# A change to a kernel

A Trainium2 kernel in raw Bass. Each change is traced through the code before it is run; then its result is given, and at the end why.

## The inputs

From the reference program:

~~~python
D_MODEL = 1024
BATCH = 1
SEQ = 512
DEPTH = 2
CHUNK = 64
N_META = 16
N_MIXERS = 2
D_FF = 4 * D_MODEL
EPS = 1e-6
M_HEADS = 8
M_DQK = D_MODEL // (2 * M_HEADS)
M_DV = D_MODEL // M_HEADS
M_QK = M_HEADS * M_DQK
M_V = M_HEADS * M_DV
M_IN = 2 * M_QK + 2 * M_V + 2 * M_HEADS
M_CHUNK = 64
A_HEADS = 8
A_DH = D_MODEL // (2 * A_HEADS)
A_DV = 2 * A_DH
Q_BLOCK = 128
SUBLN_EPS = 1e-5
N_MLSTM = (DEPTH + 1) // 2
N_DIFF = DEPTH // 2
kernel_name = "hybrid_mlstm_diffattn_stream_encoder"
_drawn_inputs = setup_inputs
def setup_inputs(seed: int = 0) -> dict:
    key = jax.random.key(seed)
    ks = jax.random.split(key, 16)
    nrm = jax.random.normal
    f32 = jnp.float32
    x = nrm(ks[0], (BATCH, SEQ, D_MODEL), f32)
    meta_tokens = nrm(ks[1], (N_META, D_MODEL), f32)
    norm_gains = 1.0 + 0.02 * nrm(ks[2], (DEPTH, 2, D_MODEL), f32)
    mlstm_w_in = nrm(ks[3], (N_MLSTM, D_MODEL, M_IN), f32) * D_MODEL ** -0.5
    ig_bias = 0.1 * nrm(ks[4], (N_MLSTM, M_HEADS), f32)
    fg_bias = jnp.linspace(3.0, 6.0, M_HEADS, dtype=f32)[None, :] + 0.1 * nrm(ks[5], (N_MLSTM, M_HEADS), f32)
    mlstm_b_gate = jnp.concatenate([ig_bias, fg_bias], axis=-1)
    mlstm_head_gain = 1.0 + 0.02 * nrm(ks[6], (N_MLSTM, M_V), f32)
    mlstm_w_out = nrm(ks[7], (N_MLSTM, M_V, D_MODEL), f32) * M_V ** -0.5
    diff_w_in = nrm(ks[8], (N_DIFF, D_MODEL, 3 * D_MODEL), f32) * D_MODEL ** -0.5
    diff_lambda = 0.1 * nrm(ks[9], (N_DIFF, 4, A_DH), f32)
    diff_head_gain = 1.0 + 0.02 * nrm(ks[10], (N_DIFF, A_HEADS * A_DV), f32)
    diff_w_out = nrm(ks[11], (N_DIFF, A_HEADS * A_DV, D_MODEL), f32) * (A_HEADS * A_DV) ** -0.5
    mlp_w_up = nrm(ks[12], (DEPTH, D_MODEL, D_FF), f32) * D_MODEL ** -0.5
    mlp_w_down = nrm(ks[13], (DEPTH, D_FF, D_MODEL), f32) * D_FF ** -0.5
    final_gain = 1.0 + 0.02 * nrm(ks[14], (D_MODEL,), f32)
    return {"x": x, "meta_tokens": meta_tokens, "norm_gains": norm_gains,
            "mlstm_w_in": mlstm_w_in, "mlstm_b_gate": mlstm_b_gate,
            "mlstm_head_gain": mlstm_head_gain, "mlstm_w_out": mlstm_w_out,
            "diff_w_in": diff_w_in, "diff_lambda": diff_lambda,
            "diff_head_gain": diff_head_gain, "diff_w_out": diff_w_out,
            "mlp_w_up": mlp_w_up, "mlp_w_down": mlp_w_down, "final_gain": final_gain}
def setup_inputs(seed=0):
    import zlib
    import numpy as np
    out = dict(_drawn_inputs(seed))
    spreads = {}
    factors = {'mlstm_head_gain': 5.08, 'diff_lambda': 8.0, 'diff_head_gain': 7.245, 'final_gain': 2.853}
    for name, (base, spread) in spreads.items():
        noise = np.random.default_rng([zlib.crc32(name.encode()), seed]).standard_normal(out[name].shape)
        drawn = base * np.exp(spread * noise) if base else spread * noise
        out[name] = __import__('jax').numpy.asarray(drawn.astype(out[name].dtype))
    for name, factor in factors.items():
        out[name] = (out[name] * factor).astype(out[name].dtype)
    return out
~~~

## The kernel

This version passes the check below. Parts that the changes do not touch are left out, as marked.

~~~python
from contextlib import ExitStack
import math
import concourse.bass as bass
from concourse import mybir
ALU = mybir.AluOpType
ACT = mybir.ActivationFunctionType
AX = mybir.AxisListType
F32 = mybir.dt.float32
F32R = mybir.dt.float32r
BF16 = mybir.dt.bfloat16
ds = bass.ds
P = 128
# ... lines 13 to 19 left out
GROUPS = FF // D
# ... lines 21 to 38 left out
PAIRS = 8 * GROUPS
def is_up(i):
    return 0 <= i < PAIRS and i % 8 < 4
def crossed(i):
    return is_up(i) and i >= PLAIN
PRODUCTS = ("A11", "A12", "S2", "S3", "S1", "S4", "A22")
def pe_order():
    for i in range(PAIRS):
# ... lines 47 to 49 left out
DONE = counted(pe_order())
READY = counted((i, e) for i in range(PAIRS) for e in (("A1", "S23", "S14", "A22") if crossed(i) else (0, 1)))
PLAINS = counted((i, m) for i in range(PAIRS) if not crossed(i) for m in range(2))
RANK = counted(i for i in range(PAIRS) if crossed(i))
N_DONE, N_READY, N_PLAIN, N_CROSSED = (len(x) for x in (DONE, READY, PLAINS, RANK))
SUMS = {"C11": 1, "U2": 2, "U3": 3, "C22": 4, "U4": 5, "C12": 6, "C21": 7}
FREED = {"A12": "C11", "S2": "U2", "S3": "U3", "S1": "U4", "S4": "C12", "A22": "C21"}
SLOT = {"A11": 0, "A12": 1, "S2": 2, "S3": 3, "S1": 4, "S4": 5, "A22": 6}
FORM = {"S1": 0, "S2": 1, "S3": 2, "A22": 3}
# ... lines 59 to 98 left out
def program(nc, a, out):
    with ExitStack() as ctx:
# ... lines 101 to 119 left out
        al = new("al", [P, CB, T], F32R)
        a_end = cursor[0]
        ring_at = cursor[0]
        wh = new("wh", [P, RING, CB, P], F32R)
        wl = new("wl", [P, RING, CB, P], F32R)
        raw = new("raw", [P, RAW, CB, 2 * P])
        tbuf = new("tbuf", [P, T])
        abuf_at = cursor[0]
        abuf = new("abuf", [P, T])
        acc = new("acc", [P, T])
        rb = new("rb", [P, T])
        ident = new("ident", [P, P])
        ones_r = new("ones_r", [P, P], F32R)
        ones = ones_r[:, :].bitcast(F32)
        head_mean = new("head_mean", [P, P], F32R)
        gains = new("gains", [P, 56])
        eps_d = new("eps_d", [P, 1])
        eps_s = new("eps_s", [P, 1])
        bias_i = new("bias_i", [HEADS, 1])
        bias_f = new("bias_f", [64, 1])
        stat = new("stat", [P, 2, 8])
        lam = new("lam", [P, 8])
        ucol = new("ucol", [P, 5, HEADS])
        arena = cursor[0]
        w0 = [arena]
        xin = place("xin", [P, 4, D], F32, w0, limit)
        meta_in = place("meta_in", [NMETA, D], F32, w0, limit)
        gain_rows = place("gain_rows", [32, P], F32, w0, limit)
        more_rows = place("more_rows", [24, P], F32, w0, limit)
        w0 = [arena]
        qkf, vf0, nf = (place(n, [P, T], F32, w0, limit) for n in ("qkf", "vf0", "nf"))
        sqh, sql = (place(n, [P, T], F32R, w0, limit) for n in ("sqh", "sql"))
        dmat = place("dmat", [P, DW], F32, w0, limit)
        phi, plo = (place(n, [P, DW], F32R, w0, limit) for n in ("phi", "plo"))
        dsum_at = w0[0]
        dsum = place("dsum", [P, T], F32, w0, limit)
        dsl = place("dsl", [P, T], F32R, [dsum_at], limit)
        dsh = place("dsh", [P, T], F32R, w0, limit)
        ks, qhs, qls, vh, vl, of, mbc, nmbc = (
            [place(f"{name}{par}", shape, dt, w0, limit) for par in range(2)]
            for name, shape, dt in (("ks", [P, T], F32R), ("qhs", [P, T], F32R), ("qls", [P, T], F32R),
                                    ("vh", [P, 5, P], F32R), ("vl", [P, 5, P], F32R), ("of", [P, T], F32), ("mbc", [P, T], F32),
                                    ("nmbc", [P, T], F32)))
        w0 = [arena]
        th = place("th", [P, 4, 4, HALF], F32R, w0, limit)
        t_at = w0[0]
        tl = place("tl", [P, 4, 4, HALF], F32R, w0, limit)
        tf = place("tf", [P, 4, 4, HALF], F32, [t_at], limit)
        r0, half_at = [ring_at], w0[0]
        hi, lo, lof = [], [], []
        for half, at in ((0, r0), (1, w0)):
            hi.append(place(f"hi{half}", [P, 28, P], F32R, at, limit))
            lo_at = at[0]
            lo.append(place(f"lo{half}", [P, 28, P], F32R, at, limit))
            lof.append(place(f"lof{half}", [P, 28, P], F32, [lo_at], limit))
        u2, u3, u4 = (place(n, [P, HALF], F32, r0, ring_at + 2 * RING * CB * P * 4) for n in ("u2", "u3", "u4"))
        tb = [tbuf, place("tbuf1", [P, T], F32, w0, limit)]
        ab = [abuf, place("abuf1", [P, T], F32, w0, limit)]
        t1 = place("t1", [P, HALF], F32, w0, limit)
        yn = [place(f"yn{q}", [P, 2, T], F32, [at + 8 * P * 4], at + 20 * P * 4)
              for q, at in enumerate((ring_at, ring_at + 28 * P * 4, half_at, half_at + 28 * P * 4))]
        w0 = [a_at]
        gx, gabs, gexp, gln, glf, gone = (place(n, [64, T], F32, w0, a_end)
                                          for n in ("gx", "gabs", "gexp", "gln", "glf", "gone"))
        gi, gb, gu, gm, gnm = (place(n, [HEADS, T], F32, w0, a_end) for n in ("gi", "gb", "gu", "gm", "gnm"))
        graw = place("graw", [P, CB, 16], F32, w0, a_end)
        gwh = place("gwh", [P, CB, 40], F32R, w0, a_end)
        gwl = place("gwl", [P, CB, 40], F32R, w0, a_end)
        lamv = place("lamv", [P, 4, DQK], F32, [arena], limit)
        w0 = [arena]
        vf1 = place("vf1", [P, T], F32, w0, limit)
        qf1 = vf1
        kf1 = place("kf1", [P, T], F32, w0, limit)
        s3 = [ring_at + 3 * CB * P * 4], [ring_at + (RING + 3) * CB * P * 4]
        qm = [[place(f"qm0{c}", [P, X], F32R, s3[0], limit) for c in range(2)],
              [place(f"qm1{c}", [P, X], F32R, w0, limit) for c in range(2)]]
        qst = [[place(f"qst0{c}", [P, X], F32R, s3[1], limit) for c in range(2)],
               [place(f"qst1{c}", [P, X], F32R, w0, limit) for c in range(2)]]
        z6 = [a_at + 6 * T * 4], [a_at + (CB + 6) * T * 4]
        khm = [[place(f"khm0{c}", [P, T], F32R, z6[0], a_end) for c in range(2)],
# ... lines 200 to 213 stand in the diff
        es = [[place("e00", [P, T], F32, w0, limit), place("e01", [P, T], F32, w0, limit)],
              [tbuf, place("e11", [P, T], F32, w0, limit)]]
        zf = place("zf", [P, X], F32, w0, limit)
        sqh1 = place("sqh1", [P, X], F32R, w0, limit)
        sql1 = place("sql1", [P, X], F32R, [abuf_at + 4 * NMETA], limit)
        hg = place("hg", [P, CB, X], F32, [y_at], y_end)
        fin = place("fin", [P, 4, D], F32, [arena], limit)
        ps = ctx.enter_context(nc.psum_tensor("ps", [P, 8, 512], F32))
        gate_rows = nc.dram_tensor("gate_rows", [2 * HEADS, T], F32).ap()
        def sem(name):
            return ctx.enter_context(nc.semaphore(name))
        def sems(names):
            return [sem(n) for n in names.split()]
        raw_in = [sem(f"raw_in{i}") for i in range(RAW)]
        mrow_in = [sem(f"mrow_in{i}") for i in range(2)]
        nrow_in = [sem(f"nrow_in{i}") for i in range(2)]
        small_in, gains_in, more_in, meta_come, lamv_in, m_sent, nm_sent, out_sent = sems("small_in gains_in more_in meta_come lamv_in m_sent nm_sent out_sent")
        ones_made, consts, ident_made, gain_t, gain_rd, gw_zero, gwh_done, gw_ready = sems(
            "ones_made consts ident_made gain_t gain_rd gw_zero gwh_done gw_ready")
        x_t, hx_rd, meta_t0, hm_rd = sems("x_t hx_rd meta_t0 hm_rd")
        split_hi, split_lo, unit_done, evac = sems("split_hi split_lo unit_done evac")
        h_ready, yh_done, y_ready, sq_done, acc_done, sum_done, ln_done, rb_ready = sems(
            "h_ready yh_done y_ready sq_done acc_done sum_done ln_done rb_ready")
        sqa_done, ah_done, a_ready = sems("sqa_done ah_done a_ready")
        m_raw = [sem(f"m_raw{i}") for i in range(RAW)]
        m_hi, m_lo, s_made, m_done, c_done, m_relu, m_evac = sems("m_hi m_lo s_made m_done c_done m_relu m_evac")
        yn_done, t_made, th_done, tl_done, y2_hi, y2_lo, t1_done = sems("yn_done t_made th_done tl_done y2_hi y2_lo t1_done")
        gate_mm, gate_dve, gate_act, u_t, ucol_rd = sems("gate_mm gate_dve gate_act u_t ucol_rd")
        sq_hi, sq_lo, sq_hi1, sq_lo1 = sems("sq_hi sq_lo sq_hi1 sq_lo1")
        p_done, ph_done, vh_done, vl_done = sems("p_done ph_done vh_done vl_done")
        stack_hi, stack_lo, v_t, dexp, dready, emn_done = sems(
            "stack_hi stack_lo v_t dexp dready emn_done")
        s_done, p_ready, pv_done, den_done, num_rd, den_sq, x_rd, ssq_done, t_rd = sems(
            "s_done p_ready pv_done den_done num_rd den_sq x_rd ssq_done t_rd")
        dsum_first, dsum_done, dsh_done, dsl_done = sems("dsum_first dsum_done dsh_done dsl_done")
        lsig, w_done, hln_done, e_done, rs_rd, z_mul, zh_rd, z_ready = sems(
            "lsig w_done hln_done e_done rs_rd z_mul zh_rd z_ready")
        x_in = [sem(f"x_in{i}") for i in range(4)]
        unit_in = [sem(f"unit_in{i}") for i in range(3)]
        half_in = sem("half_in")
        qhi_done, qlo_done, khi_done, klo_done, v_t1, vt_rd1, meta_t, meta_rd = sems(
            "qhi_done qlo_done khi_done klo_done v_t1 vt_rd1 meta_t meta_rd")
        pv_done1, pv_rd1, ssq_done1, hln_done1, rs_rd1, z_mul1, zh_rd1 = sems(
            "pv_done1 pv_rd1 ssq_done1 hln_done1 rs_rd1 z_mul1 zh_rd1")
        sc_done = [sem(f"sc_done{c}") for c in range(2)]
        max_done = [sem(f"max_done{c}") for c in range(2)]
        exp_done = [sem(f"exp_done{c}") for c in range(2)]
        rden_rd, e1_rd, attn_rd, at_t, at_rd, atl_rd = sems("rden_rd e1_rd attn_rd at_t at_rd atl_rd")
        mask_base, mask_half, mask_made, qm_done, vtl_rd1, metal_rd, vm_rd1, vm_dup, meta_dup = sems(
            "mask_base mask_half mask_made qm_done vtl_rd1 metal_rd vm_rd1 vm_dup meta_dup")
        lam_dve, lam_act = sems("lam_dve lam_act")
        hg_done, fsum, fln, frs, fmul_act, fmul_dve = sems("hg_done fsum fln frs fmul_act fmul_dve")
        out_t = [sem(f"out_t{i}") for i in range(2)]
        w_in0, w_in1 = a["mlstm_w_in"][0], a["diff_w_in"][0]
        w_out0, w_out1 = a["mlstm_w_out"][0], a["diff_w_out"][0]
        def columns(w, c0, n):
            return w.rearrange("(k p) m -> p k m", p=P)[:, :, ds(c0, n)]
        def halves(t):
            return t.rearrange("p (s n) -> p s n", s=2)
        def banks(u, spans):
            b = 2 * (u % 2)
            return ps[:, b:b + 2, 0:HALF] if len(spans) == 2 else ps[:, u % 4, 0:X]
        def tokens(t, spans):
            return halves(t) if len(spans) == 2 else t[:, NMETA:T]
        def mlp_shape(layer):
            return (0, HALF) if layer == 0 else (NMETA, X // 2)
        def slots(i, m):
            return slice(20 * m, 20 * m + CB)
        def plain_bank(layer, i, m):
            k = 2 * (i % 8) + m
            if is_up(i):
                return UP_BANKS[layer][k]
            k -= 8
            if layer == 0:
                return 4 + 2 * m
            return LAST_BANKS[k] if i >= PAIRS - 4 else 4 + k % 4
        def plain_out(layer, i, m):
            b = plain_bank(layer, i, m)
            return ps[:, b:b + 2, 0:HALF] if layer == 0 else ps[:, b, 0:X]
        def last_use(i, item):
            p = i - 2
            if crossed(p):
                return DONE[p, item]
            return DONE[p, 1 if item in ("S4", "A22") else 0]
        def last_plain_use(i, m):
            p = i - 2
            if crossed(p):
                return DONE[p, "A22" if m else "A12"]
            return DONE[p, m]
        block = ctx.enter_context(nc.Block())
        @block.sync
        def _(sp):
# ... lines 306 to 343 left out
                for j in range(2):
                    load(j, columns(w, 512 + 256 * j, 256), base + 4 + 2 * j - 2)
            def mlp(layer):
                up = a["mlp_w_up"][layer]
                down = a["mlp_w_down"][layer].rearrange("(g k p) m -> g p k m", k=CB, p=P)
                for i in range(PAIRS):
                    g, j = i // 8, i % 4
                    if i < 2:
                        sp.wait_ge(split_lo, (U_OUT0, U_OUT1)[layer] + (6, 8)[i])
                    else:
                        sp.wait_ge(m_lo, layer * N_READY + READY[i - 2, "A22" if crossed(i - 2) else 1])
                    src = columns(up, g * D + 256 * j, 256) if is_up(i) else down[g, :, :, 256 * j:256 * j + 256]
                    sp.dma_start(raw[:, i % 2, :, :], src).then_inc(m_raw[i % 2], 16)
            head0(0, None)
            with sp.Fori(1, HEADS) as i:
                head0(i, i * 3 - 2)
            out_weights(w_out0, U_OUT0)
            mlp(0)
            for j in range(3):
                sp.wait_ge(m_lo, READY[PAIRS - 2 + j // 2, 1])
                sp.dma_start(raw[:, j // 2, :, P * (j % 2):P * (j % 2) + P], columns(w_in1, D * j, P)).then_inc(unit_in[j], 16)
            with sp.Fori(1, HEADS) as i:
                for j in range(3):
                    load_unit(j, columns(w_in1, i * P + D * j, P), i * 3 + (U_IN1 + j - 2))
            out_weights(w_out1, U_OUT1)
            mlp(1)
            for i in range(4):
                sp.wait_ge(fmul_act, i + 1)
                sp.wait_ge(fmul_dve, i + 1)
                sp.dma_start(out[0, P * i:P * (i + 1), :], fin[:, i, :]).then_inc(out_sent, 16)
            sp.wait_ge(out_sent, 4 * 16)
        @block.gpsimd
        def _(pool):
            nc.gpsimd.memset(ones, 1.0).then_inc(ones_made, 1)
            pool.wait_ge(ones_made, 1)
            nc.gpsimd.affine_select(out=ident[:, :], in_=ones, compare_op=ALU.is_equal, fill=0.0, base=0,
                                    pattern=[[-1, P]], channel_multiplier=1).then_inc(ident_made, 1)
            nc.gpsimd.memset(gwh[:, :, :].bitcast(F32), 0.0).then_inc(gw_zero, 1)
            nc.gpsimd.memset(gwl[:, :, :].bitcast(F32), 0.0).then_inc(gw_zero, 1)
            nc.gpsimd.memset(eps_d[:, :], EPS).then_inc(consts, 1)
            nc.gpsimd.memset(eps_s[:, :], SUBLN_EPS).then_inc(consts, 1)
            nc.gpsimd.memset(head_mean[:, :].bitcast(F32), 1.0 / P).then_inc(consts, 1)
            pool.wait_ge(consts, 3)
            for par in range(2):
                nc.gpsimd.memset(qls[par][64:128, :].bitcast(F32), 0.0).then_inc(consts, 1)
            pool.wait_ge(consts, 5)
            for c in range(1, CB):
                pool.wait_ge(sq_done, c + 1)
                wait(pool, acc_done, c if c > 1 else 0)
                nc.gpsimd.tensor_tensor(acc[:, :], abuf[:, :] if c == 1 else acc[:, :], (abuf, tbuf)[c % 2][:, :],
                                        ALU.add).then_inc(acc_done, 2 if c == 1 else 1)
            nc.gpsimd.memset(gone[:, :], 1.0).then_inc(consts, 1)
            pool.wait_ge(consts, 6)
            pool.wait_ge(gate_dve, 8)
            pool.dma_start(gate_rows[0:HEADS, :], gm[:, :]).then_inc(m_sent, 16)
            pool.wait_ge(gate_dve, 10)
            pool.dma_start(gate_rows[HEADS:2 * HEADS, :], gnm[:, :]).then_inc(nm_sent, 16)
            pool.wait_ge(m_sent, 16)
            def m_row(n, p):
                pool.dma_start(mbc[p][:, :], gate_rows[ds(n, 1), :].broadcast_to([P, T])).then_inc(mrow_in[p], 16)
            def nm_row(n, p):
                pool.dma_start(nmbc[p][:, :], gate_rows[ds(n + HEADS, 1), :].broadcast_to([P, T])).then_inc(nrow_in[p], 16)
            def step0(hd, par, pair):
                n1, n2 = hd + 1, hd + 2
                if exists(n2):
                    wait(pool, dexp, n1)
                    m_row(n2, par)
                if exists(n1):
                    pool.wait_ge(dexp, n1 + 1)
                    for c0, w in DIAG:
                        blk = dmat[0:w, c0:c0 + w]
                        last = nc.gpsimd.affine_select(out=blk, in_=blk, compare_op=ALU.is_ge, fill=0.0, base=0,
                                                       pattern=[[1, w]], channel_multiplier=-1)
                    last.then_inc(dready, 1)
                if exists(n2):
                    if isinstance(hd, int) and n2 == 0:
                        pool.wait_ge(nm_sent, 16)
                    wait(pool, x_rd, n1)
                    nm_row(n2, par)
            for hd in range(-2, HEADS):
# ... lines 424 to 430 stand in the diff
                nc.gpsimd.memset(vmeta[par][:, :].bitcast(F32), 0.0).then_inc(mask_made, 1)
            pool.wait_ge(mask_base, 1)
            nc.gpsimd.affine_select(out=qmask[0:64, :], in_=qmask[0:64, :], compare_op=ALU.is_ge, fill=0.0, base=0,
                                    pattern=[[1, X]], channel_multiplier=-P)
            nc.gpsimd.affine_select(out=kmask[0:64, :], in_=kmask[0:64, :], compare_op=ALU.is_ge, fill=0.0,
                                    base=-NMETA - 64, pattern=[[1, T]], channel_multiplier=-P).then_inc(mask_base, 1)
            pool.wait_ge(mask_base, 2)
            nc.gpsimd.affine_select(out=qmask[0:64, :], in_=qmask[0:64, :], compare_op=ALU.is_ge, fill=0.0, base=63,
                                    pattern=[[-1, X]], channel_multiplier=P)
            nc.gpsimd.affine_select(out=kmask[0:64, :], in_=kmask[0:64, :], compare_op=ALU.is_ge, fill=0.0,
# ... lines 441 to 446 stand in the diff
                    nc.gpsimd.tensor_copy(khm[par][c][b1:b1 + 64, :], kmask[b1:b1 + 64, :]).then_inc(mask_made, 1)
            pool.wait_ge(mask_made, 10)
            nc.gpsimd.memset(att_meta[:, :].bitcast(F32), 0.0).then_inc(mask_made, 1)
            with pool.Fori(0, HEADS) as i:
                pool.wait_ge(sq_hi1, i + 1)
                nc.gpsimd.tensor_tensor(sql1[:, :], abuf[:, NMETA:T], sqh1[:, :].bitcast(F32),
                                        ALU.subtract).then_inc(sq_lo1, 1)
        @block.scalar
        def _(act):
            def copy(o, i, scale=1.0):
                return nc.scalar.activation(o, i, ACT.Copy, scale=scale)
            def split(u, k, layer):
                if k % 2 == 0:
                    o = u - (U_OUT0, U_OUT1)[layer]
                    act.wait_ge(raw_in[k // 2], 32 * layer + 16 + 16 * (o == 6) if k == 2 else 16 * layer + 16)
                wait(act, unit_done, u - RING + 1)
                copy(wh[:, k, :, :], raw[:, k // 2, :, P * (k % 2):P * (k % 2) + P]).then_inc(split_hi, 1)
            def split_unit(u, j, layer, head):
                act.wait_ge(unit_in[j], head * 16 + (CAME[layer][j] + 1) * 16)
                if layer == 0 and j == 0:
                    act.wait_ge(half_in, head * 16 + 16)
                wait(act, unit_done, u - 2)
                copy(wh[:, j, :, :], raw[:, j // 2, :, P * (j % 2):P * (j % 2) + P]).then_inc(split_hi, 1)
            def norm_prep(n, b, spans):
                t0 = spans[0][0]
                copy(yh[:, b, t0:T], h[:, b, t0:T], gains[:, 8 * n + b:8 * n + b + 1]).then_inc(yh_done, 1)
                wait(act, acc_done, 8 * n + b if n > 0 else b - 1)
                sq = tbuf if n == 0 and b % 2 else abuf
                nc.scalar.activation(sq[:, t0:T], h[:, b, t0:T], ACT.Square).then_inc(sq_done, 1)
            def norm_factor(n, spans, bank=B_SUM):
                act.wait_ge(sum_done, n + 1)
                src = ps[:, bank:bank + 2, 0:HALF] if len(spans) == 2 else ps[:, bank, 0:X]
                nc.scalar.activation(tokens(rb[:, :], spans), src, ACT.Ln, bias=eps_d[:, 0:1], scale=1.0 / D).then_inc(ln_done, 1)
                act.wait_ge(ln_done, n + 1)
                nc.scalar.activation(tokens(rb[:, :], spans), tokens(rb[:, :], spans), ACT.Exp, scale=-0.5).then_inc(rb_ready, 1)
            nc.scalar.preload_act_table_set("natural_log_exp_and_others")
            act.dma_start(gain_rows[:, :], a["norm_gains"].rearrange("l n (c p) -> (l n c) p", p=P)).then_inc(gains_in, 16)
            act.dma_start(meta_in[:, :], a["meta_tokens"]).then_inc(meta_come, 16)
            for n, (name, first) in enumerate((("mlstm_head_gain", "l"), ("diff_head_gain", "l"), ("final_gain", ""))):
                src = a[name].rearrange("l (c p) -> (l c) p" if first else "(c p) -> c p", p=P)
                act.dma_start(more_rows[8 * n:8 * n + 8, :], src).then_inc(more_in, 16)
            act.wait_ge(meta_t0, 1)
            copy(h[:, :, 0:NMETA], ps[:, 7, 0:P].rearrange("p (c t) -> p c t", t=NMETA)).then_inc(hm_rd, 1)
            act.wait_ge(hm_rd, 1)
            act.wait_ge(gain_rd, 1)
            for c in range(CB):
                act.wait_ge(hx_rd, c + 1)
                norm_prep(0, c, ALL)
                if c in (0, 2):
                    split_unit(c // 2, c // 2, 0, 0)
            split_unit(2, 2, 0, 0)
            norm_factor(0, ALL, 4)
            fg = slice(FG_ROW, FG_ROW + HEADS)
            act.wait_ge(gate_dve, 2)
            nc.scalar.activation(gabs[fg, :], gx[fg, :], ACT.Abs).then_inc(gate_act, 1)
            act.wait_ge(gate_act, 1)
            nc.scalar.activation(gexp[fg, :], gabs[fg, :], ACT.Exp, scale=-1.0).then_inc(gate_act, 1)
            act.wait_ge(gate_act, 2)
            nc.scalar.activation(gln[fg, :], gexp[fg, :], ACT.Ln, bias=1.0).then_inc(gate_act, 1)
            def decays(n1, par, pair):
                wait(act, dsum_done, n1)
                act.wait_ge(mrow_in[1 - par], pair * 16 + 16 * (par + 1))
                for n, (j, t0, t1, _, _) in enumerate(PIECES):
                    rows = TILES0[j][1]
                    last = nc.scalar.activation(dmat[0:rows, DCOL[n]:DCOL[n + 1]], mbc[1 - par][0:rows, t0:t1], ACT.Exp,
                                                bias=ucol[0:rows, j, ds(n1, 1)], scale=-1.0)
                last.then_inc(dexp, 1)
            def row(par, pair):
                act.wait_ge(nrow_in[1 - par], pair * 16 + 16 * (par + 1))
                nc.scalar.activation(nmbc[1 - par][:, :], nmbc[1 - par][:, :], ACT.Exp, scale=2.0).then_inc(emn_done, 1)
            def step0(hd, par, pair):
                n1, nxt = hd + 1, exists(hd + 1)
                first = isinstance(hd, int) and hd < 0
                if exists(hd):
                    wait(act, pv_done, hd)
                    for n, (c0, c1) in enumerate(P_CUTS):
                        act.wait_ge(p_done, hd * len(P_CUTS) + (n + 1))
                        rows = 16 if c0 == D_FULL else P
                        copy(phi[0:rows, c0:c1], dmat[0:rows, c0:c1]).then_inc(ph_done, 1)
                if nxt and not first:
# ... lines 527 to 593 left out
            def plain_hi(layer, i, m):
                act.wait_ge(m_raw[i % 2], 16 * (PAIRS // 2 * layer + i // 2 + 1))
                if i >= 2:
                    act.wait_ge(m_done, layer * N_DONE + last_plain_use(i, m))
# ... lines 598 to 610 left out
            def mlp(layer, spans):
                t0, w = mlp_shape(layer)
                mid = t0 + w
                items, ranks, norm = layer * N_DONE, layer * N_CROSSED, 2 * layer + 1
                def form_hi(i, group):
                    act.wait_ge(s_made, 4 * (ranks + RANK[i] - 1) + (3 if group == "S23" else 4))
                    act.wait_ge(m_done, items + last_use(i, "S3" if group == "S23" else "S4"))
                    rows = slice(8, 16) if group == "S23" else slice(16, 24)
                    copy(hi[1 - i % 2][:, rows, :], lof[1 - i % 2][:, rows, :]).then_inc(m_hi, 1)
                def natural_hi(i, both):
                    act.wait_ge(m_raw[i % 2], 16 * (PAIRS // 2 * layer + i // 2 + 1))
                    act.wait_ge(m_done, items + last_use(i, "A12" if both else "A22"))
# ... lines 623 to 626 left out
                def snap(i):
                    act.wait_ge(m_done, items + DONE[i, "A11"])
# ... lines 629 to 653 left out
                def finish(i, m):
                    if is_up(i):
                        squares(i, m)
                    elif i >= PAIRS - 4:
                        last_down(i, m)
                def scaled_hi(q):
                    act.wait_ge(yn_done, 8 * layer + 8)
                    act.wait_ge(m_done, items + DONE[3, 1])
# ... lines 662 to 666 left out
                for i in range(PAIRS):
# ... lines 668 to 683 left out
                    elif 1 <= i < PAIRS - 1:
                        plain_hi(layer, i + 1, 1)
                    if not crossed(i):
                        if layer == 0 and i == PAIRS - 1:
                            act.wait_ge(m_done, DONE[i, 0])
# ... lines 689 to 696 left out
                    if i + 2 < PAIRS:
# ... lines 698 to 701 left out
                    elif layer == 0 and i == PAIRS - 1:
# ... lines 703 to 706 left out
                finish(PAIRS - 1, 1)
# ... lines 708 to 711 left out
            act.wait_ge(m_done, N_DONE)
# ... lines 713 to 821 left out
        def _(dve):
# ... lines 823 to 1006 left out
            def mlp(layer, spans):
                t0, w = mlp_shape(layer)
                mid = t0 + w
                items, ranks, norm = layer * N_DONE, layer * N_CROSSED, 2 * layer + 1
                gain = lambda kb: gains[:, 8 * norm + kb:8 * norm + kb + 1]
                def form(i, name, after):
# ... lines 1013 to 1018 left out
                    if name == "S1":
                        if i in (8, 9):
                            dve.wait_ge(y2_lo, 4 * layer + 4)
                        dve.wait_ge(m_raw[i % 2], 16 * (PAIRS // 2 * layer + i // 2 + 1))
                    wait(dve, s_made, after and made + after)
                    dve.wait_ge(m_done, items + last_use(i, name))
# ... lines 1025 to 1031 left out
                def natural_lo(i, both):
                    dve.wait_ge(m_hi, layer * N_READY + READY[i, "A1" if both else "A22"])
# ... lines 1034 to 1038 left out
                def total(i, name):
# ... lines 1040 to 1042 left out
                    if name == "C11":
                        dve.wait_ge(m_done, items + DONE[i, "A12"])
# ... lines 1045 to 1047 left out
                    elif name == "U2":
                        dve.wait_ge(m_done, items + DONE[i, "S2"])
                        wait(dve, c_done, base)
                        o, x, y = u2[:, 0:w], t1[:, 0:w], p("S2")
                    elif name == "U3":
                        dve.wait_ge(m_done, items + DONE[i, "S3"])
                        dve.wait_ge(c_done, base + SUMS["U2"])
                        o, x, y = u3[:, 0:w], u2[:, 0:w], p("S3")
                    elif name == "C22":
                        dve.wait_ge(m_done, items + DONE[i, "S1"])
# ... lines 1058 to 1062 left out
                    elif name == "C12":
                        dve.wait_ge(m_done, items + DONE[i, "S4"])
                        dve.wait_ge(c_done, base + SUMS["U4"])
                        o, x, y = tb[0][:, second], u4[:, 0:w], p("S4")
                    else:
                        dve.wait_ge(m_done, items + DONE[i, "A22"])
                        dve.wait_ge(c_done, base + SUMS["U3"])
                        o, x, y = tb[1][:, first], u3[:, 0:w], p("A22")
# ... lines 1071 to 1075 left out
                def evacuate(i, m):
                    dve.wait_ge(m_done, items + DONE[i, m])
# ... lines 1078 to 1087 left out
                    if i >= PAIRS - 4:
# ... lines 1089 to 1126 left out
                for i in range(PAIRS):
# ... lines 1128 to 1148 left out
                    elif 1 <= i < PAIRS - 1:
# ... lines 1150 to 1152 left out
                    if layer == 0 and i == PAIRS - 1:
# ... lines 1154 to 1172 left out
                    elif i + 2 < PAIRS:
                        plain_lo(layer, i + 2, 0)
                    elif layer == 0 and i == PAIRS - 1:
# ... lines 1176 to 1187 left out
                evacuate(PAIRS - 1, 1)
# ... lines 1189 to 1318 left out
        def _(pe):
# ... lines 1320 to 1483 left out
            def mlp(layer, spans):
                t0, w = mlp_shape(layer)
                mid = t0 + w
                items, ranks, norm = layer * N_DONE, layer * N_CROSSED, 2 * layer + 1
                ready, plains = layer * N_READY, layer * N_PLAIN
                u_out = (U_OUT0, U_OUT1)[layer]
                def plain(i, m):
# ... lines 1491 to 1498 left out
                    if crossed(i - 1) and m == 0:
                        pe.wait_ge(c_done, 7 * ranks + summed(i - 1, "U3" if layer == 1 and i == PAIRS - 4 else "U2"))
                    if layer == 1 and i in (PAIRS - 4, PAIRS - 3):
                        pe.wait_ge(c_done, 7 * ranks + summed(PAIRS - 5, (("U3", "U4"), ("C12", "C21"))[i - PAIRS + 4][m]))
# ... lines 1503 to 1513 left out
                    last.then_inc(m_done, 1)
                def product(i, name):
                    n = 7 * (i % 8) + PRODUCTS.index(name)
                    bank = n % 8
                    if name in ("A11", "S2", "S1", "A22"):
                        group = {"A11": "A1", "S2": "S23", "S1": "S14", "A22": "A22"}[name]
# ... lines 1520 to 1545 left out
                    last.then_inc(m_done, 1)
                for i, item in pe_order():
                    if item in (0, 1):
# ... lines 1549 to 1551 left out
                        k = 2 * (i - PAIRS + 4) + item
# ... lines 1553 to 1732 left out
~~~

## The check

Each version is built for the chip and then run in the instruction-level simulator with its race detector on. The run must end, and the outputs must be finite and agree with the reference within bounds. A version can fail by a data race, a semaphore race, a deadlock, NaN or inf, wrong values, a read of memory that it has not written, or a refusal by the build. The simulator fills memory that was never written with NaN and refuses most reads of bytes that still belong to an earlier tile.

## Change 1, to the kernel above

~~~diff
--- before.py
+++ after.py
@@ -200,14 +200,14 @@
                [place(f"khm1{c}", [P, T], F32R, w0, limit) for c in range(2)]]
         klh = [[place(f"klh0{c}", [P, T], F32R, z6[1], a_end) for c in range(2)],
                [place(f"klh1{c}", [P, T], F32R, w0, limit) for c in range(2)]]
+        vth_at = w0[0]
         vth1 = [place(f"vth1{par}", [P, 4, P], F32R, w0, limit) for par in range(2)]
         vtl1 = [place(f"vtl1{par}", [P, 4, P], F32R, w0, limit) for par in range(2)]
         vmeta = [place(f"vmeta{par}", [96, P], F32R, w0, limit) for par in range(2)]
-        att_at = w0[0]
         ath = place("ath", [P, 4, X], F32R, w0, limit)
         atl = place("atl", [P, 4, X], F32R, w0, limit)
         att_meta = place("att_meta", [96, X], F32R, w0, limit)
-        w0_mask = [att_at]
+        w0_mask = [vth_at]
         qmask = place("qmask", [P, X], F32, w0_mask, limit)
         kmask = place("kmask", [P, T], F32, w0_mask, limit)
         attn = place("attn", [P, 4, T], F32, w0, limit)
@@ -424,7 +424,7 @@
                 step0(hd, hd % 2, hd // 2)
             pool.wait_ge(z_ready, HEADS)
             pool.dma_start(lamv[:, :, :], a["diff_lambda"][0:1].broadcast_to([P, 4, DQK])).then_inc(lamv_in, 16)
-            pool.wait_ge(m_done, N_DONE)
+            pool.wait_ge(m_done, DONE[PAIRS - 5, "A22"])
             nc.gpsimd.memset(qmask[0:64, :], NEG)
             nc.gpsimd.memset(kmask[0:64, :], 1.0).then_inc(mask_base, 1)
             for par in range(2):
@@ -441,6 +441,8 @@
                                     base=NMETA + P - 1, pattern=[[-1, T]], channel_multiplier=P).then_inc(mask_base, 1)
             pool.wait_ge(mask_half, 1)
             for par in (1, 0):
+                if par == 0:
+                    pool.wait_ge(m_done, N_DONE)
                 for c in range(2):
                     b1 = 64 - 64 * c
                     nc.gpsimd.tensor_copy(qm[par][c][b1:b1 + 64, :], qmask[b1:b1 + 64, :]).then_inc(mask_made, 1)
~~~

### Trace

1. Hunks, in order.
 - Layout: `vth_at = w0[0]` is set before `vth1`, `att_at` goes, and `w0_mask = [vth_at]` moves `qmask` and `kmask`. No other cursor moves.
 - Pool: the wait before the mask memsets drops from `N_DONE` to `DONE[PAIRS - 5, "A22"]`.
 - Pool: `wait_ge(m_done, N_DONE)` now precedes the `par == 0` copies into `qm[0]` and `khm[0]`.

2. Layer 1 offsets from `arena`, with T = 528, X = 512: `vf1` 0, `kf1` 2112, `qm1*` 4224 to 8320, `qst1*` to 12416, `khm1*` to 16640, `klh1*` to 20864. So `vth_at` = 20864; `vth1` ends at 24960, `vtl1` at 29056, `vmeta` at 30080. `qmask` now takes 20864 to 22912 and `kmask` 22912 to 25024. They cover both `vth1` tiles and the first 64 bytes of `vtl1[0]`. There is no space growth, and the name `att_at` has no other printed use.

3. Offsets during the layer 0 MLP: `th` 0 to 16896, `tl`/`tf` to 33792, `hi1` and `lo1` from 33792 to 62464, then `tbuf1`, `abuf1`, `t1`. The old `kmask` ran from 32128 to 34240, across the start of `hi1`, whose weights are used until the end. The new masks lie wholly in `tl`. `vmeta`, 29056 to 30080, also lies in `tl`. The early memsets therefore need `tl` free, and not `hi1`.

4. Is `tl` free at the new wait? PAIRS = 8*GROUPS, and with FF = 4*D this is 32. Pair 27 has 27 % 8 = 3, so it is an up pair and the last one that can be crossed; pairs 28 to 31 are down pairs. `PRODUCTS` ends in "A22", and the waits in `plain` on `summed(PAIRS - 5, ...)` treat pair 27 as crossed. The T operands fit four of the seven products of the crossed up pairs, those named in `FORM`; `y2_lo` is waited for at pairs 8 and 9. The Trainium skill's tensor-engine page says matmuls start and complete in program order, so the counted `m_done` covers every earlier product. The operand lines of `product` and `plain` are left out, as is the body of `pe_order`; the printed structure gives no use of `tl` by a down pair.

5. Could another engine still read `tf` or write `tl` then? Its splitting must precede the products that read it, and `dve.wait_ge(y2_lo, 4 * layer + 4)` stands at pair 8. The PE wait chain behind pair 27 covers those writes, so long as the omitted `product` waits cover them.

6. The `par = 1` copies write `qm[1]` (4224 to 8320) and `khm[1]` (12416 to 16640), both inside `th`, which dies with `tl`. The `par = 0` copies write `qm[0]` from `ring_at + 3*CB*P*4` and `khm[0]` at `a_at + 6*T*4`. The ring carries `hi0`/`lo0`, and the activations may still be read by down pairs. Those writes follow `pool.wait_ge(m_done, N_DONE)`, which closes them.

7. Does `att_meta`, 46464 to 48512 in the `hi1`/`lo1` area, go early? Its memset follows `pool.wait_ge(mask_made, 10)`. The count is 2 from `vmeta` and 8 from copies (2 par × 2 c × 2), so 10 includes the `par = 0` copies, issued after `N_DONE`. Closed.

8. Is there a new cycle through `mask_half`? Its producer is left out. If it follows the MLP on its engine, Pool merely waits as before; MLP progress needs no printed Pool increment after `lamv_in`. A producer acting early writes only the upper mask halves, also in `tl`, after `mask_base`. `m_done` has PE as its only printed source, and a lower threshold meets ordered increments. No deadlock or semaphore race appears.

9. Are the masks intact until their last read? The old overlay was `ath`, written only after scores, which need the finished `qm` and `khm`. The new overlay is `vth1`, written after the head 0 V transpose, which by data alone needs no mask. The last mask read is the `par = 0` copy of `qmask`/`kmask`, counted in `mask_made`. A writer of `vth1` must be ordered behind that count. Those writers and any `mask_made` wait in front of them are left out. `vmeta` is zeroed by Pool before V's meta rows enter it, so V's path does need some `mask_made` wait, but its threshold and place relative to the first `vth1` write are not printed. This remains open as a possible race.

10. Operands are unchanged in engine, dtype and partition start: Pool touches only SBUF, rows 0 or 64. The mask lower halves go through `mask_base` waits and `mask_half`, so the skill's warning about different Q7 cores is not newly met.

11. Weighing: the early writes fit exactly in the dead `th` and `tl`, and the live destinations keep `N_DONE`. The riskiest new access is the first `vth1` write over `qmask`; its closing line is not printed. The forecast leans to a pass, with an unordered `vth1` write against Pool's mask reads as the main alternative.

Verdict before the run: it passes the check (chance of passing: 66 in 100).

### Result

The version passed the check. It also gave the right result on a Trainium2 chip.

## Why change 1 passed

A near version failed with a data race:

~~~text
RaceCondition: Single-core race (core 0)
WRITE(kmask_165) without proper synchronization with prior op READ(hi1_109) which is PE instruction #4567, but this WRITE is only synchronized with PE instructions through #4563.
Prior Instruction I-9474 :  PE Matmult out=[dt.float32@ps_set+2560:[[4096, 128], [1, 264]]] in=[dt.float32r@al_53_set+264:[[4224, 128], [1, 264]], dt.float32r@hi1_109_set:[[3584, 128], [1, 128]]] start_tensor_calc=False stop_tensor_calc=False tile_size=(128, 128) tile_position=(0, 0) 
Current Instruction I-550 :  PL Memset out=[dt.float32@kmask_165_set:[[528, 64], [1, 528]]] mode=Const constant=1065353216  update:S[mask_base]++1
~~~

From that version to this one:

~~~diff
--- before.py
+++ after.py
@@ -201,12 +201,12 @@
         klh = [[place(f"klh0{c}", [P, T], F32R, z6[1], a_end) for c in range(2)],
                [place(f"klh1{c}", [P, T], F32R, w0, limit) for c in range(2)]]
+        vth_at = w0[0]
         vth1 = [place(f"vth1{par}", [P, 4, P], F32R, w0, limit) for par in range(2)]
         vtl1 = [place(f"vtl1{par}", [P, 4, P], F32R, w0, limit) for par in range(2)]
         vmeta = [place(f"vmeta{par}", [96, P], F32R, w0, limit) for par in range(2)]
-        att_at = w0[0]
         ath = place("ath", [P, 4, X], F32R, w0, limit)
         atl = place("atl", [P, 4, X], F32R, w0, limit)
         att_meta = place("att_meta", [96, X], F32R, w0, limit)
-        w0_mask = [att_at]
+        w0_mask = [vth_at]
         qmask = place("qmask", [P, X], F32, w0_mask, limit)
         kmask = place("kmask", [P, T], F32, w0_mask, limit)
~~~

Moving the mask memsets ahead of the end of the layer 0 MLP is safe only if both masks lie in memory that is already dead by then. Relative to `arena`, `th` spans 0 to 16896, `tl`/`tf` 16896 to 33792, and `hi1` 33792 to 48128.

With `w0_mask = [vth_at]`, `qmask` is 20864 to 22912 and `kmask` 22912 to 25024, both wholly inside `tl`. The wait `DONE[PAIRS - 5, "A22"]` follows the last crossed pair. The down pairs' `hi1` reads may still run, but the masks no longer touch them.

The near version differs only in this placement. With `w0_mask = [att_at]`, `kmask` ran from 32128 to 34240, which takes the first 448 bytes of `hi1`. Its message names that pair: the Pool memset I-550 of `kmask` is ordered with PE only through #4563, while the matmul I-9474, PE #4567, still reads `hi1`.

The remaining early Pool writes stay off live data. `qm[1]` and `khm[1]` fall in `th`. `qm[0]` and `khm[0]`, in the ring and activation areas, follow `pool.wait_ge(m_done, N_DONE)`. `att_meta` at 46464 to 48512, over `hi1` and `lo1`, follows `mask_made` 10, which needs those copies.

The deciding rule comes from the code's byte offsets and the message: a wait frees only the bytes whose last reader it covers.

The trace in hindsight. The forecast was right. Step 3 decided it: it found that the old `kmask` crossed into `hi1` and that the new masks lie inside `tl`, the pair the near version's message names. Steps 6 and 7 closed the live destinations.

The offsets, the 64 bytes in `vtl1[0]` and the `mask_made` total of 10 recount correctly.

Steps 4 and 5 rested partly on omitted operands and waits, step 8 on the omitted `mask_half` producer, and step 9 on omitted `vth1` writers. The pass settles these for the simulated run: no race of `vth1` writes against mask reads, no early use of `tl`, no deadlock. On the chip, the reported result was right; that alone does not prove each ordering.

To carry over. When a wait is lowered so that scratch initialisation starts earlier, compute the byte range of every buffer written after it and match it against operands still read past the new threshold, including a tail that crosses into the next tile.
